# A change to a kernel

A Trainium2 kernel in Tile. Each change is traced through the code before it is run; then its result is given, and at the end why.

## The inputs

From the reference program:

~~~python
D_MODEL = 1024
BATCH = 1
SEQ = 2048
DEPTH = 1
DEC_BATCH = 1
DEC_SEQ = 1024
PAST_LEN = 128
MIX_WIDTH = D_MODEL
FOURIER_WIDTH = MIX_WIDTH // 2
FOURIER_GROUP_DIM = 128
FOURIER_GROUPS = FOURIER_WIDTH // FOURIER_GROUP_DIM
SGU_WIDTH = MIX_WIDTH - FOURIER_WIDTH
SGU_HEAD_DIM = 128
SGU_HEADS = SGU_WIDTH // SGU_HEAD_DIM
CHUNK = 128
IN_COLS = FOURIER_WIDTH + 2 * SGU_WIDTH
D_FF = 2816
CONV_WIDTH = 3
EPS = 1e-6
kernel_name = "fnet_gmlp_hybrid_encoder"
_drawn_inputs = setup_inputs
def setup_inputs(seed: int = 0) -> dict:
    key = jax.random.key(seed)
    ks = jax.random.split(key, 16)
    f32 = jnp.float32
    nrm = lambda k, shp, sc: jax.random.normal(k, shp, f32) * sc
    gain = lambda k, shp: 1.0 + 0.05 * jax.random.normal(k, shp, f32)
    return {
        "x_prompt": jax.random.normal(ks[0], (BATCH, SEQ, D_MODEL), f32),
        "x_sample": jax.random.normal(ks[1], (DEC_BATCH, DEC_SEQ, D_MODEL), f32),
        "pre_mix_norm": gain(ks[2], (DEPTH, D_MODEL)),
        "w_in": nrm(ks[3], (DEPTH, D_MODEL, IN_COLS), D_MODEL ** -0.5),
        "sgu_norm": gain(ks[4], (DEPTH, SGU_HEADS, SGU_HEAD_DIM)),
        "w_spatial": nrm(ks[5], (DEPTH, SGU_HEADS, CHUNK, CHUNK), CHUNK ** -0.5),
        "b_spatial": nrm(ks[6], (DEPTH, SGU_HEADS, CHUNK), 0.02),
        "w_out": nrm(ks[7], (DEPTH, MIX_WIDTH, D_MODEL), MIX_WIDTH ** -0.5),
        "post_mix_norm": gain(ks[8], (DEPTH, D_MODEL)),
        "pre_ffn_norm": gain(ks[9], (DEPTH, D_MODEL)),
        "w_up": nrm(ks[10], (DEPTH, D_MODEL, 2 * D_FF), D_MODEL ** -0.5),
        "conv_w": nrm(ks[11], (DEPTH, CONV_WIDTH, 2 * D_FF), CONV_WIDTH ** -0.5),
        "conv_b": nrm(ks[12], (DEPTH, 2 * D_FF), 0.02),
        "w_down": nrm(ks[13], (DEPTH, D_FF, D_MODEL), D_FF ** -0.5),
        "post_ffn_norm": gain(ks[14], (DEPTH, D_MODEL)),
    }
def setup_inputs(seed=0):
    import zlib
    import numpy as np
    out = dict(_drawn_inputs(seed))
    spreads = {}
    factors = {'b_spatial': 4.877, 'conv_b': 3.523}
    for name, (base, spread) in spreads.items():
        noise = np.random.default_rng([zlib.crc32(name.encode()), seed]).standard_normal(out[name].shape)
        drawn = base * np.exp(spread * noise) if base else spread * noise
        out[name] = __import__('jax').numpy.asarray(drawn.astype(out[name].dtype))
    for name, factor in factors.items():
        out[name] = (out[name] * factor).astype(out[name].dtype)
    return out
~~~

## The kernel

This version passes the check below. Parts that the changes do not touch are left out, as marked.

~~~python
import math
from collections import defaultdict
from contextlib import ExitStack
import numpy as np
import concourse.bass as bass
import concourse.tile as tile
from concourse import mybir
from concourse._compat import with_exitstack
F32 = mybir.dt.float32
F32R = mybir.dt.float32r
I32 = mybir.dt.int32
AF = mybir.ActivationFunctionType
ALU = mybir.AluOpType
D = 1024
FF = 2816
NFT = FF // 128
EPS = 1e-6
NT = 3072
SEQS = (2048, 1024)
TOK0 = (0, 2048)
def _tiles(b, par, kt):
    if b == 0:
        return 4 * par + kt, 8 + 4 * par + kt
    return 16 + 4 * par + kt, 16 + 4 * par + 2 + kt
# ... lines 25 to 31 left out
):
    nc = tc.nc
    U = ctx.enter_context(tc.tile_pool(name="u", bufs=43))
    H = ctx.enter_context(tc.tile_pool(name="h", bufs=14))
    C = ctx.enter_context(tc.tile_pool(name="c", bufs=1))
    S = ctx.enter_context(tc.tile_pool(name="s", bufs=3))
    def unit(name, dt=F32, shape=(128, 1024)):
        return U.tile(list(shape), dt, tag="u", name=name)
    def half(name, dt=F32, shape=(128, 512)):
        return H.tile(list(shape), dt, tag="h", name=name)
    consts = []
    def const(name, src, shape):
        t = C.tile(list(shape), F32, name=name, tag=name)
        consts.append((t, src))
        return t
    def const_load():
        for t, src in consts:
            nc.sync.dma_start(t, src)
        consts.clear()
# ... lines 51 to 66 left out
    power = C.tile([128, 8], F32, name="power")
    nc.gpsimd.memset(power, -0.5)
    class Rsqrt:
        def __init__(self, ss, k, n, name, out=None):
            v = S.tile([128, k], F32, tag=f"nv{k}", name=f"{name}_v")
            self.y = S.tile([128, k], F32, tag=f"ny{k}", name=f"{name}_y") if out is None else out
            nc.gpsimd.tensor_scalar(v, ss, 1.0 / n, EPS, op0=ALU.mult, op1=ALU.add)
            nc.gpsimd.tensor_tensor(self.y, v, power[:, :k], op=ALU.pow)
        def col(self, i):
            return self.y[:, i : i + 1]
    def split(src, h, l, eng=None):
        nc.scalar.copy(h, src)
        (eng or vec).tensor_tensor(l, src, h.bitcast(F32), op=ALU.subtract)
    def split_scaled(src, col, h, l):
        nc.scalar.mul(h, src, col)
        vec.scalar_tensor_tensor(l, src, col, h.bitcast(F32), op0=ALU.mult, op1=ALU.subtract)
    PS = ctx.enter_context(tc.tile_pool(name="ps", bufs=8, space=bass.MemoryType.PSUM))
    def bank(name):
        return PS.tile([128, 512], F32, tag="b", name=name)
    events = defaultdict(list)
    LOAD, PREP, MM, OUT, STORE = range(5)
    def at(slot, order, fn, *args):
        events[slot].append((order, len(events[slot]), fn, args))
    B11, B21, T4, T2, T3, T1, B22 = range(7)
    def right_sums(t1, b11, b12, b21, b22, last=True):
        nc.gpsimd.tensor_tensor(t1, b12, b11, op=ALU.subtract)
        nc.gpsimd.tensor_tensor(b12, b22, b12, op=ALU.subtract)
        nc.gpsimd.tensor_tensor(b11, b12, b11, op=ALU.add)
        if last:
            nc.gpsimd.tensor_tensor(b21, b11, b21, op=ALU.subtract)
    class Stage:
        def __init__(self, name, n, srcs):
            self.name, self.n, self.srcs = name, n, srcs
            self.raw, self.op = {}, [None] * 7
        def load(self, j, parts=(0, 2)):
            for a in parts:
                m = min(2, self.n - a)
                if m > 0:
                    r = unit(f"sr{self.name}{j}{a}", F32, (128, 2, 512))
                    self.srcs(j, a, m, r)
                    self.raw.setdefault(j, []).extend(r[:, i] for i in range(m))
        def prep(self, j, ks=range(4)):
            for k in ks:
                if k >= self.n:
                    return
                r = self.raw[j][k]
                t = unit(f"so{self.name}{j}{k}", F32R, (128, 2, 512))
                nc.scalar.copy(t[:, 0], r)
                eng = vec if k % 2 == 0 or self.name[0] == 'w' or self.name == 'x0' and j in (B11, T2) else nc.gpsimd
                eng.tensor_tensor(t[:, 1], r, t[:, 0].bitcast(F32), op=ALU.subtract)
                self.raw[j][k] = None
                self.op[j] = (self.op[j] or []) + [t]
    class Step:
        POOL = ()
        ORDER = tuple(range(7))
        LEAD = 2
        CHAIN = ()
        def __init__(self, stage, nm):
            self.stage, self.nm, self.n = stage, nm, stage.n
            self.w, self.p = {}, {}
        def load(self):
            self.raw = [unit(f"ra{i}{self.nm}", F32, (128, 8, 128))[:, : 2 * self.n] for i in range(2)]
            self.fetch()
        def sums(self):
            n = self.n
            a11, a12 = self.raw[0][:, :n], self.raw[0][:, n:]
            a21, a22 = self.raw[1][:, :n], self.raw[1][:, n:]
            s1, s2, s3, s4 = (half(f"s{i}{self.nm}", F32, (128, 4, 128))[:, :n] for i in range(4))
            nc.gpsimd.tensor_tensor(s1, a21, a22, op=ALU.add)
            nc.gpsimd.tensor_tensor(s2, s1, a11, op=ALU.subtract)
            nc.gpsimd.tensor_tensor(s3, a11, a21, op=ALU.subtract)
            nc.gpsimd.tensor_tensor(s4, a12, s2, op=ALU.subtract)
            self.left = [a11, a12, a22, s2, s3, s1, s4]
        def prep(self, j):
            if j < 3:
                n = self.n
                src = (self.raw[0][:, :n], self.raw[0][:, n:], self.raw[1][:, n:])[j]
            else:
                src = self.left[j]
            t = unit(f"w{j}{self.nm}", F32R, (128, 2, 4, 128))[:, :, : self.n]
            split(src, t[:, 0], t[:, 1], nc.gpsimd if j in self.POOL else None)
            self.w[j] = t
        def mm(self, j):
            chained = j in self.CHAIN[1:]
            ps = self.p[j] = self.p[self.CHAIN[0]] if chained else bank(f"p{j}{self.nm}")
            w, op, n = self.w.pop(j), self.stage.op[j], self.n
            for k in range(n):
                for a, b in ((0, 0), (0, 1), (1, 0)):
                    nc.tensor.matmul(
                        ps, lhsT=w[:, a, k], rhs=op[k][:, b], start=k == 0 and a + b == 0 and not chained,
                        stop=k == n - 1 and a == 1, skip_group_check=j in self.CHAIN,
                    )
# ... lines 159 to 179 left out
        def quads(self, i):
            return (self.c21, self.c22) if i else (self.c11, self.c12)
    def place(s, step, which=None):
        step.s0, step.by = (s, 1) if which is None else (s + which, 2)
    def pos(step, k):
        return step.s0 + min(k, 0) + step.by * min(max(k, 0), 6) + max(k - 6, 0)
    def steps(step, ahead=2):
        at(pos(step, -6), LOAD, step.load)
        at(pos(step, -ahead), PREP - 0.2, step.sums)
        products(step)
    def products(step):
        for i, j in enumerate(step.ORDER):
            at(pos(step, i) - step.LEAD, PREP, step.prep, j)
            at(pos(step, i), MM, step.mm, j)
            at(pos(step, i), OUT, step.post, j)
    def turnover(s, stage, order=tuple(range(7)), lead=6, span=10):
        for n in range(28):
            j, k = order[n // 4], n % 4
            d = s - lead + n * span // 28
            if k % 2 == 0:
                at(d - 3, LOAD, stage.load, j, (k,))
            at(d, PREP + 0.1, stage.prep, j, (k,))
    rd = const("rd", rdft, [128, 128])
# ... lines 203 to 205 left out
    rall = C.tile([128, 24], F32, name="rall")
# ... lines 207 to 209 left out
    def wft_load(q):
        wft.append(unit(f"wft{q}", F32, (128, 4, 256)))
        nc.sync.dma_start(wft[q], wfT[:, :, q * 256 : q * 256 + 256])
    def ws_load():
        raws["ws"] = half("wsr", F32, (128, 4, 128))
        nc.sync.dma_start(raws["ws"], wsT)
        nc.sync.dma_start(gsg, g_sgu)
    def ws_split():
        split(raws.pop("ws"), wsh, wsl)
# ... lines 219 to 234 left out
    def wf_store():
        for e in range(2):
            for i in range(4):
                nc.sync.dma_start(wf_d[e, i], wf[e][i].bitcast(F32).rearrange("p k n -> p (k n)"))
    def wf_reload(i):
        for e in range(2):
            wf[e][i] = unit(f"wg{e}{i}", F32R, (128, 2, 512))
            nc.sync.dma_start(wf[e][i].bitcast(F32).rearrange("p k n -> p (k n)"), wf_d[e, i])
    stats = {}
    class Stat:
        def __init__(self, pr):
            self.pr, self.xc = pr, []
            stats[pr] = self
        def load(self):
            for j in range(2):
                t = unit(f"xc{self.pr}{j}")
                nc.sync.dma_start(t, xc[2 * self.pr + j])
                self.xc.append(t)
        def scale(self):
            pr = self.pr
            ss = S.tile([128, 2], F32, tag="ss1", name=f"ss1_{pr}")
            for j in range(2):
                nc.scalar.activation(self.xc[j], self.xc[j], AF.Square, accum_out=ss[:, j : j + 1])
            self.ss = ss
        def root(self):
            pr = self.pr
            self.r = Rsqrt(self.ss, 2, D, f"r1_{pr}", out=rall[:, 2 * pr : 2 * pr + 2])
    class Fourier:
        def __init__(self, n):
            self.n = n
        def load(self):
            self.xr = unit(f"xT{self.n}")
            nc.sync.dma_start(self.xr, xT[self.n])
        def prep(self):
            self.h, self.l = unit(f"xh{self.n}", F32R), unit(f"xl{self.n}", F32R)
            split(self.xr, self.h, self.l)
        def mm(self, ks=range(8)):
            if ks[0] == 0:
                self.pz = bank(f"pz{self.n}")
            for k in ks:
                xs = slice(k * 128, (k + 1) * 128)
                for a, e in ((self.h, 0), (self.h, 1), (self.l, 0)):
                    nc.tensor.matmul(
                        self.pz, lhsT=a[:, xs], rhs=wf[e][k // 2][:, k % 2],
                        start=k == 0 and a is self.h and e == 0, stop=k == 7 and a is self.l,
                    )
        def out(self):
            self.zt = half(f"z{self.n}")
            vec.tensor_scalar(self.zt, self.pz, stats[self.n // 2].r.col(self.n % 2), None, op0=ALU.mult)
        def store(self):
            nc.sync.dma_start(z_d[self.n], self.zt)
    class Heads(Stage):
        def load(self, q):
            a, b = q % 2, q // 2
            ts = [unit(f"wr{q}{i}", F32, (128, 2, 512)) for i in range(2)]
            for i, t in enumerate(ts):
                k = 4 * a + 2 * i
                nc.sync.dma_start(t, wuv[k : k + 2, :, 1 - b].rearrange("k p n -> p k n"))
            raws["uv", q] = ts
        def scale(self, q):
            for k in range(4):
                t = raws["uv", q][k // 2][:, k % 2]
                vec.tensor_scalar(t, t, gpre[:, 4 * (q % 2) + k : 4 * (q % 2) + k + 1], None, op0=ALU.mult)
        def sums(self, i):
            b11, b21, b12, b22 = (raws["uv", q][i] for q in range(4))
            t1 = unit(f"wt1{i}", F32, (128, 2, 512))
            right_sums(t1, b11, b12, b21, b22)
            for j, t in ((T4, b21), (T2, b11), (T3, b12), (T1, t1), (B22, b22)):
                self.raw.setdefault(j, []).extend([t[:, 0], t[:, 1]])
        def prep_first(self, j):
            q = (B11, B21).index(j)
            self.raw[j] = [t[:, e] for t in raws["uv", q] for e in range(2)]
            self.prep(j)
    class Gate(Step):
        def __init__(self, stage, pr):
            super().__init__(stage, f"g{pr}")
            self.pr = pr
        def fetch(self):
            for i in range(2):
                nc.sync.dma_start(self.raw[i].rearrange("p k n -> p (k n)"), xT[2 * self.pr + i])
# ... lines 315 to 333 left out
        def gelu(self, t, j):
            nc.scalar.activation(t[:, j], t[:, j], AF.Gelu_apprx_tanh, scale=stats[self.pr].r.col(j))
        def vout(self, j):
            if j == 0:
                self.vs = S.tile([128, 8], F32, tag="vs", name=f"vs{self.nm}")
            self.gelu(self.v2, j)
            sq = half(f"sq{self.nm}{j}")
            for hd in range(4):
                cs = slice(hd * 128, (hd + 1) * 128)
                nc.scalar.activation(
                    sq[:, cs], self.v2[:, j, cs], AF.Square, accum_out=self.vs[:, 4 * j + hd : 4 * j + hd + 1]
                )
        def uout(self, j):
            self.gelu(self.u2, j)
        def vscale(self):
            self.rv = Rsqrt(self.vs, 8, 128, f"rv{self.nm}")
        def vnorm(self, j):
            v2 = self.v2
            for hd in range(4):
                cs = slice(hd * 128, (hd + 1) * 128)
                vec.scalar_tensor_tensor(
                    v2[:, j, cs], v2[:, j, cs], self.rv.col(4 * j + hd), gsg[:, cs], op0=ALU.mult, op1=ALU.mult
                )
        def vsplit(self):
            self.vh = unit(f"vh{self.nm}", F32R, (128, 2, 512))
            self.vl = unit(f"vl{self.nm}", F32R, (128, 2, 512))
            split(self.v2, self.vh, self.vl)
        def spatial(self):
            self.sv = []
            for hp in range(2):
                sv = bank(f"sv{self.nm}{hp}")
                for e in range(2):
                    hd = 2 * hp + e
                    cs = slice(hd * 128, (hd + 1) * 128)
                    o = sv[:, e * 256 : (e + 1) * 256]
                    nc.tensor.matmul(o, lhsT=wsh[:, hd], rhs=self.vh[:, :, cs], start=True, stop=False)
                    nc.tensor.matmul(o, lhsT=wsh[:, hd], rhs=self.vl[:, :, cs], start=False, stop=False)
                    nc.tensor.matmul(o, lhsT=wsl[:, hd], rhs=self.vh[:, :, cs], start=False, stop=True)
                self.sv.append(sv)
        def gate(self):
            for hd in range(4):
                cs = slice(hd * 128, (hd + 1) * 128)
                e = hd % 2
                vec.scalar_tensor_tensor(
                    self.u2[:, :, cs],
                    self.sv[hd // 2][:, e * 256 : (e + 1) * 256].rearrange("p (j c) -> p j c", j=2),
                    bsp[:, hd : hd + 1], self.u2[:, :, cs], op0=ALU.add, op1=ALU.mult,
                )
# ... lines 382 to 398 left out
        def turned(self):
            self.gT = unit(f"gT{self.nm}", F32, (128, 4, 2, 128))
            for j in range(2):
                off = 64 * ((1 - j) if self.mir else j)
                vec.tensor_copy(
                    self.gT[:, :, :, off : off + 64],
                    self.pt[j].rearrange("p (h e c) -> p h e c", h=4, e=2),
                )
# ... lines 407 to 420 left out
    NB = 12
    SB, SA = NB, NB + 7 * 12
# ... lines 423 to 446 left out
    def fourier_events(s, f):
        if s > 1:
            at(s - 2, LOAD if s > 2 else MM + 0.1, f.load)
        if s > 0:
            if s > 1:
                at(s - 1, PREP, f.prep)
            at(s, MM, f.mm)
        at(s, OUT, f.out)
        at(s + 3, STORE, f.store)
    at(0, MM, begin)
    for n in range(24):
        fourier_events(n if n < NB else SA + n - NB, fourier[n])
    for pr in range(12):
        if 0 < 2 * pr < NB:
            at(2 * pr - 2, LOAD if pr > 1 else MM + 0.1, stats[pr].load)
            at(2 * pr - 1, PREP + 0.3, stats[pr].scale)
            at(2 * pr - 1, OUT + 0.5, stats[pr].root)
    at(10, STORE, wf_store)
    for q, s in enumerate((1, 2, 3, 4)):
        at(s, LOAD + 0.5, heads.load, q)
        at(s + 2, PREP + 0.5, heads.scale, q)
    at(4, PREP + 0.6, heads.prep_first, B11)
# ... lines 469 to 471 left out
    for j, s in ((T4, 9), (T2, 10), (T3, 11), (T1, 12), (B22, 13)):
        at(s, PREP + 0.6, heads.prep, j)
    at(7, LOAD + 0.5, ws_load)
    at(9, PREP + 0.5, ws_split)
    for i in range(4):
        at(SA - 6 + i, LOAD, wf_reload, i)
    for pr in range(12):
        s = SB + 7 * pr
# ... lines 480 to 482 left out
        if 2 * pr >= NB:
            at(s - 5, LOAD, stats[pr].load)
            at(s - 3, OUT + 0.5, stats[pr].scale)
            at(s - 2, OUT + 0.5, stats[pr].root)
# ... lines 487 to 497 left out
        at(s + 15, OUT + 0.5, g.turned)
        at(s + 16, STORE, g.gstore)
    gpm = None
    pmt = C.tile([128, 2], F32R, name="pmt")
    WP, WQ, WG, W4 = [], [], [], []
    def pm_load():
        nonlocal gpm
        gpm = unit("gpm")
        nc.sync.dma_start(gpm, g_pm)
        pmr = S.tile([128, 2], F32, tag="pmr", bufs=1, name="pmr")
        nc.sync.dma_start(pmr, pm)
        vec.tensor_copy(pmt, pmr)
    def wg_load(i):
        raws["g", i] = unit(f"wgr{i}")
        nc.sync.dma_start(raws["g", i], wg[i])
    def wg_split(i):
        h, l = unit(f"wgh{i}", F32R), unit(f"wgl{i}", F32R)
        split(raws.pop(("g", i)), h, l)
        WG.append((h, l, 128))
    def wf_load(key, i, s1, s2):
        n = s1.shape[0]
        a, b = unit(f"w{key}a{i}"), unit(f"w{key}b{i}")
        nc.sync.dma_start(a[:n], s1)
        nc.sync.dma_start(b[:n], s2)
        raws[key, i] = (a, b, n)
    def wf_split(key, i, op, to):
        a, b, n = raws.pop((key, i))
        nc.gpsimd.tensor_tensor(a[:n], a[:n], b[:n], op=op)
        h, l = unit(f"w{key}h{i}", F32R), unit(f"w{key}l{i}", F32R)
        split(a[:n], h[:n], l[:n])
        to.append((h, l, n))
    def w4_load():
        a, b = unit("w4a"), unit("w4b")
        for q in range(3):
            nc.sync.dma_start(a[32 * q : 32 * q + 32], w14)
            nc.sync.dma_start(b[32 * q : 32 * q + 32], w24)
        raws["4"] = (a, b)
    def w4_split():
        a, b = raws.pop("4")
        nc.gpsimd.tensor_tensor(a[:96], a[:96], b[:96], op=ALU.add)
        h = unit("w4h", F32R)
        nc.scalar.copy(h[:96], a[:96])
        vec.tensor_sub(h[64:96], a[64:96], h[64:96].bitcast(F32))
        W4.append(h)
    def product(o0, o1, aparts, wparts, first=True, last=True, chain=False):
        n_last = len(aparts) - 1
        for i, ((ah, al), (w_h, w_l, n)) in enumerate(zip(aparts, wparts)):
            for a, w, st, sp in (
                (ah, w_h, first and i == 0, False), (ah, w_l, False, False), (al, w_h, False, last and i == n_last)
            ):
                for c, o in ((0, o0), (1, o1)):
                    nc.tensor.matmul(
                        o, lhsT=a, rhs=w[:n, c * 512 : (c + 1) * 512], start=st, stop=sp, skip_group_check=chain
                    )
    OFFS = (0, 128, 260, 384)
    p4z = [C.tile([128, 96], F32, name=f"p4z{i}") for i in range(2)]
    for t in p4z:
        vec.memset(t, 0.0)
    GROUPS = [(0, 3), (6, 4), (14, 4)]
    KPAIRS = [(k0 + i, k0 + n + i) for k0, n in GROUPS for i in range(n)]
    def wd_load(i):
        ka, kb = KPAIRS[i]
        bs = [half(f"wd{i}{q}") for q in range(4)]
        for q in range(4):
            c = (q % 2) * 512
            nc.sync.dma_start(bs[q], wd[(ka, kb)[q // 2], :, c : c + 512])
        raws["wd", i] = bs
    def wd_sums(i, n):
        bs = raws["wd", i]
        if n == 0:
            bs.append(half(f"wt{i}"))
        b11, b12, b21, b22, t1 = bs
        out, x, y, op = (
            (t1, b12, b11, ALU.subtract), (b12, b22, b12, ALU.subtract),
            (b11, b12, b11, ALU.add), (b21, b21, b11, ALU.subtract),
        )[n]
        nc.gpsimd.tensor_tensor(out, x, y, op=op)
    def wd_store(i):
        b11, b12, b21, _, t1 = raws.pop(("wd", i))
        for q, t in enumerate((t1, b11, b12, b21)):
            nc.sync.dma_start(wo_d[q, i], t)
    class Side:
        def __init__(self, b, par):
            self.b, self.par, self.n = b, par, SEQS[b] // 256
            self.zz, self.hl = {}, {}
        def load(self, st):
            zz = unit(f"zz{self.b}{self.par}{st}", F32, (128, 2, 512))
            c0 = (0, 16)[self.b] + st
            nc.sync.dma_start(zz[:, 0], z_d[c0])
            nc.sync.dma_start(zz[:, 1], z_d[c0 + self.n])
            self.zz[st] = zz
        def prep(self, sts):
            for st in sts:
                zz = self.zz[st]
                vec.tensor_tensor(zz[:, 0], zz[:, 0], zz[:, 1], op=(ALU.add, ALU.subtract)[self.par])
            for st in sts:
                hl = unit(f"ehl{self.b}{self.par}{st}", F32R, (128, 2, 512))
                split(self.zz.pop(st)[:, 0], hl[:, 0], hl[:, 1])
                self.hl[st] = (hl[:, 0], hl[:, 1])
    class Mix:
        def __init__(self, i, side, kt):
            self.i, self.side, self.kt = i, side, kt
            self.b, self.par, self.n = side.b, side.par, side.n
            self.nm = f"{self.b}{self.par}{kt}"
            self.tiles = _tiles(self.b, self.par, kt)
            self.special = self.par == 0 and kt == 0
            self.raw, self.th, self.tl = {}, {}, {}
            self.g, self.xr, self.e, self.t1 = {}, {}, {}, {}
        def tload(self, cs):
            t = unit(f"tr{self.nm}{cs}", F32, (128, 8, 128))[:, : self.n]
            nc.sync.dma_start(t, (tab0, tab1)[self.b][cs, self.par, self.kt])
            self.raw[cs] = t
        def tprep(self, cs):
            self.th[cs] = unit(f"th{self.nm}{cs}", F32R, (128, 8, 128))[:, : self.n]
            self.tl[cs] = unit(f"tl{self.nm}{cs}", F32R, (128, 8, 128))[:, : self.n]
            split(self.raw.pop(cs), self.th[cs], self.tl[cs])
        def dft(self):
            pq = bank(f"pq{self.nm}")
            for cs, (c0, c1) in enumerate(((0, 260), (260, 512))):
                for st in range(self.n):
                    h, l = self.side.hl[st]
                    for w, e, a, z in (
                        (self.th[cs], h, st == 0, False),
                        (self.th[cs], l, False, False),
                        (self.tl[cs], h, False, st == self.n - 1),
                    ):
                        nc.tensor.matmul(pq[:, c0:c1], lhsT=w[:, st], rhs=e[:, c0:c1], start=a, stop=z)
            self.pq = pq
        def dft_out(self):
            self.pqs = half(f"pqs{self.nm}")
            nc.scalar.copy(self.pqs, self.pq)
            self.p4 = p4z[self.i % 2]
            vec.tensor_copy(
                self.p4.rearrange("p (q c) -> p q c", q=3)[:, :, 0:4],
                self.pq[:, 256:260].unsqueeze(1).broadcast_to([128, 3, 4]),
            )
        def turn(self):
            self.pT, self.pT4 = bank(f"pT{self.nm}"), bank(f"pT4{self.nm}")
            for q, o in enumerate(OFFS):
                nc.tensor.transpose(self.pT[:, q * 128 : (q + 1) * 128], self.pqs[:, o : o + 128], idt)
            nc.tensor.transpose(self.pT4[:96, 0:128], self.p4, idt)
        def turned(self):
            ph, pl = half(f"ph{self.nm}", F32R), half(f"pl{self.nm}", F32R)
            pT = self.pT
            split(pT, ph, pl)
            q4 = S.tile([96, 128], F32R, tag="q4", bufs=2, name=f"q4{self.nm}")
            nc.scalar.copy(q4, self.pT4[:96, 0:128])
            vec.tensor_sub(q4[32:64], self.pT4[32:64, 0:128], q4[32:64].bitcast(F32))
            cut = [(ph[:, q * 128 : (q + 1) * 128], pl[:, q * 128 : (q + 1) * 128]) for q in range(4)]
            self.P, self.Q = cut[:2], cut[2:]
            self.q4 = q4
        def even(self):
            self.x = [bank(f"x{c}{self.nm}") for c in range(2)]
            product(*self.x, self.P, WP, last=False)
            for c in range(2):
                nc.tensor.matmul(
                    self.x[c], lhsT=self.q4, rhs=W4[0][:96, c * 512 : (c + 1) * 512], start=False, stop=True
                )
        def even_out(self):
            self.es = unit(f"es{self.nm}", F32, (128, 2, 512))
            for c in range(2):
                nc.scalar.copy(self.es[:, c], self.x[c])
        def odd(self):
            self.o = [bank(f"o{c}{self.nm}") for c in range(2)]
            product(*self.o, self.Q, WQ, chain=True)
        def odd_out(self):
            self.ds = self.es
            self.es = unit(f"em{self.nm}", F32, (128, 2, 512))
            for c in range(2):
                vec.tensor_sub(self.es[:, c], self.ds[:, c], self.o[c])
            if self.special:
                for c in range(2):
                    vec.tensor_copy(self.es[0:1, c], self.mid[c][0:1])
        def centre(self):
            psp = self.psp = bank(f"psp{self.nm}")
            for st in range(self.n):
                for e in range(2):
                    nc.tensor.matmul(
                        psp[:2, 0:260], lhsT=pmt, rhs=self.side.hl[st][e][:, 0:260],
                        start=st == 0 and e == 0, stop=st == self.n - 1 and e == 1,
                    )
        def centre_out(self):
            sc = 1.0 / math.sqrt(SEQS[self.b])
            row = self.row = S.tile([2, 352], F32, tag="row", bufs=1, name=f"row{self.nm}")
            nc.gpsimd.memset(row, 0.0)
            nc.scalar.mul(row[:, 0:256], self.psp[:2, 0:256], sc)
            for q in range(3):
                nc.scalar.mul(row[:, 256 + 32 * q : 260 + 32 * q], self.psp[:2, 256:260], sc)
        def centre_turn(self):
            pst = self.pst = bank(f"pst{self.nm}")
            for q, (o, w) in enumerate(((0, 128), (128, 128), (256, 96))):
                nc.tensor.transpose(pst[:w, 2 * q : 2 * q + 2], self.row[:, o : o + w], idt[:2, :2])
        def centre_turned(self):
            nm, pst = self.nm, self.pst
            h = S.tile([128, 4], F32R, tag="sph", bufs=1, name=f"sph{nm}")
            l = S.tile([128, 4], F32R, tag="spl", bufs=1, name=f"spl{nm}")
            q4 = S.tile([96, 2], F32R, tag="sq4", bufs=1, name=f"sq4{nm}")
            split(pst[:, 0:4], h, l)
            nc.scalar.copy(q4, pst[:96, 4:6])
            vec.tensor_sub(q4[32:64], pst[32:64, 4:6], q4[32:64].bitcast(F32))
            self.sp = (h, l, q4)
        def centre_mm(self):
            h, l, q4 = self.sp
            self.mid = [bank(f"mid{c}{self.nm}") for c in range(2)]
            mid = [m[:2] for m in self.mid]
            product(*mid, [(h[:, 2 * q : 2 * q + 2], l[:, 2 * q : 2 * q + 2]) for q in range(2)], WP, last=False)
            for c in range(2):
                nc.tensor.matmul(mid[c], lhsT=q4, rhs=W4[0][:96, c * 512 : (c + 1) * 512], start=False, stop=True)
        def load(self):
            for i in range(2):
                t = self.tiles[i]
                gr = half(f"gr{self.nm}{i}", F32, (128, 4, 128))
                nc.sync.dma_start(gr, gT_d[:, :, t * 128 : (t + 1) * 128])
                self.g[i] = gr
        def xload(self):
            for i in range(2):
                xr = unit(f"xr{self.nm}{i}")
                nc.sync.dma_start(xr, x_po[self.tiles[i]])
                self.xr[i] = xr
        def gprep(self, i):
            gh = half(f"gh{self.nm}{i}", F32R, (128, 4, 128))
            gl = half(f"gl{self.nm}{i}", F32R, (128, 4, 128))
            split(self.g[i], gh, gl)
            self.g[i] = [(gh[:, h], gl[:, h]) for h in range(4)]
        def direct(self):
            product(*self.o, self.g[0], WG, first=False, chain=True)
        def direct_out(self):
            for c in range(2):
                vec.tensor_add(self.ds[:, c], self.ds[:, c], self.o[c])
        def mirrored(self):
            self.m = [bank(f"m{c}{self.nm}") for c in range(2)]
            product(*self.m, self.g[1], WG)
        def mirrored_out(self):
            for c in range(2):
                vec.tensor_add(self.es[:, c], self.es[:, c], self.m[c])
        def norm(self):
            nm = self.nm
            ss = S.tile([128, 2], F32, tag="ss2", name=f"ss2{nm}")
            scr = unit(f"scr{nm}", F32, (128, 2, 512))
            self.x1 = [self.ds.rearrange("p c n -> p (c n)"), self.es.rearrange("p c n -> p (c n)")]
            scr = scr.rearrange("p c n -> p (c n)")
            for i in (1, 0):
                nc.scalar.activation(scr, self.x1[i], AF.Square, accum_out=ss[:, i : i + 1])
            self.ss2 = ss
        def rs2(self):
            self.r2 = Rsqrt(self.ss2, 2, D, f"r2{self.nm}")
        def residual(self):
            for i in (1, 0):
                m = self.x1[i]
                vec.scalar_tensor_tensor(m, m, self.r2.col(i), gpm, op0=ALU.mult, op1=ALU.mult)
                nc.gpsimd.tensor_tensor(m, m, self.xr[i], op=ALU.add)
        def squares(self):
            ss3 = self.ss3 = S.tile([128, 2], F32, tag="ss3", name=f"ss3{self.nm}")
            for i in (1, 0):
                nc.scalar.activation(self.xr[i], self.x1[i], AF.Square, accum_out=ss3[:, i : i + 1])
        def rs3(self):
            self.r3 = Rsqrt(self.ss3, 2, D, f"r3{self.nm}")
        def norm2(self):
            for i in (1, 0):
                nc.scalar.mul(self.xr[i], self.x1[i], self.r3.col(i))
        def xagain(self, i):
            self.xr[i] = unit(f"xa{self.nm}{i}")
            nc.sync.dma_start(self.xr[i], x1_d[self.tiles[i]])
        def squares_again(self, i):
            ss3 = self.ss3 = S.tile([128, 2], F32, tag="ss3", name=f"ss3{self.nm}{i}")
            for c in range(2):
                sq = half(f"sqa{self.nm}{i}{c}")
                nc.scalar.activation(
                    sq, self.xr[i][:, c * 512 : c * 512 + 512], AF.Square, accum_out=ss3[:, c : c + 1]
                )
        def rs_again(self, i):
            vec.tensor_add(self.ss3[:, 0:1], self.ss3[:, 0:1], self.ss3[:, 1:2])
            self.r3 = Rsqrt(self.ss3[:, 0:1], 1, D, f"r3{self.nm}{i}")
        def norm_again(self, i):
            nc.scalar.mul(self.xr[i], self.xr[i], self.r3.col(0))
        def x1store(self):
            for j in range(2):
                nc.sync.dma_start(x1_d[self.tiles[j]], self.x1[j])
        def hturn(self, j):
            hT = unit(f"hT{self.nm}{j}", F32, (128, 8, 128))
            for c in range(2):
                pt = bank(f"ht{self.nm}{j}{c}")
                for q in range(4):
                    o = c * 512 + q * 128
                    nc.tensor.transpose(pt[:, q * 128 : (q + 1) * 128], self.xr[j][:, o : o + 128], idt)
                for q in range(4):
                    k = 4 * c + q
                    src = pt[:, q * 128 : (q + 1) * 128]
                    if c == 0:
                        nc.scalar.mul(hT[:, k], src, gpf[:, k : k + 1])
                    else:
                        vec.tensor_scalar(hT[:, k], src, gpf[:, k : k + 1], None, op0=ALU.mult)
            self.xr[j] = hT
        def place(self, j, op):
            t = self.tiles[j]
            return xo_d[t // 8, op, :, :, (t % 4) * 128 : (t % 4) * 128 + 128]
        def hstore(self, j):
            if self.par == 0:
                nc.sync.dma_start(self.place(j, B11), self.xr[j][:, 0:4])
                nc.sync.dma_start(self.place(j, B21), self.xr[j][:, 4:8])
            else:
                nc.sync.dma_start(self.place(j, B22), self.xr[j][:, 4:8])
        def eload(self, j):
            e = unit(f"he{self.nm}{j}", F32, (128, 8, 128))
            nc.sync.dma_start(e[:, 0:4], self.place(j, B11))
            nc.sync.dma_start(e[:, 4:8], self.place(j, B21))
            self.e[j] = e
        def sums(self, j):
            t1 = half(f"t1{self.nm}{j}", F32, (128, 4, 128))
            e, o = self.e[j], self.xr[j]
            right_sums(t1, e[:, 0:4], o[:, 0:4], e[:, 4:8], o[:, 4:8], False)
            self.t1[j] = t1
        def sums_last(self, j):
            e = self.e[j]
            vec.tensor_sub(e[:, 4:8], e[:, 0:4], e[:, 4:8])
        def tstore(self, j):
            e, o = self.e[j], self.xr[j]
            for op, src in ((T1, self.t1[j]), (T3, o[:, 0:4]), (T2, e[:, 0:4]), (T4, e[:, 4:8])):
                nc.sync.dma_start(self.place(j, op), src)
    B1 = SA + 24 - NB + 2
    sides = {(b, par): Side(b, par) for b in range(2) for par in range(2)}
    mixes = []
    for (b, par), side in sides.items():
        s0 = B1 + 4 * len(mixes)
        for kt in range(SEQS[b] // 512):
            mixes.append(Mix(len(mixes), side, kt))
        parts = [[st for st in range(side.n) if 3 * st // side.n == k] for k in range(3)]
        for k, sts in enumerate(parts):
            for st in sts:
                at(s0 - 6 + k, LOAD, side.load, st)
            at(s0 - 5 + k, PREP - 0.5, side.prep, sts)
    w14 = w1p[256:288]
    w24 = w2p[256:288]
    at(B1 - 10, LOAD, pm_load)
    for i in range(2):
        at(B1 - 8 + i, LOAD, wf_load, "p", i, w1p[i * 128 : i * 128 + 128], w2p[i * 128 : i * 128 + 128])
        at(B1 - 8 + i, PREP, wf_split, "p", i, ALU.add, WP)
        at(B1 - 8 + i, LOAD, wf_load, "q", i, w2q[i * 128 : i * 128 + 128], w1q[i * 128 : i * 128 + 128])
        at(B1 - 8 + i, PREP, wf_split, "q", i, ALU.subtract, WQ)
    at(B1 - 8, LOAD, w4_load)
    at(B1 - 4, PREP, w4_split)
    for i in range(4):
        at(B1 - 3 + i // 2, LOAD, wg_load, i)
        at(B1, PREP, wg_split, i)
    def together(*fns):
        for f in fns:
            f()
    LATE = B1 + 83
    for i, m in enumerate(mixes):
        s = B1 + 4 * i
        for cs in range(2):
            at(s - 6 + cs, LOAD, m.tload, cs)
            at(s - 4 + cs, PREP, m.tprep, cs)
        at(s - 2, MM, m.dft)
        at(s - 2, OUT, m.dft_out)
        at(s - 1, MM, m.turn)
        at(s - 1, OUT, m.turned)
        at(s - 3, LOAD, m.load)
        at(s - 1, OUT - 0.5, m.gprep, 1)
        at(s, MM, m.even)
        at(s, OUT, m.even_out)
        if m.special:
            at(s - 2, MM, m.centre)
            at(s - 2, OUT, m.centre_out)
            at(s - 1, MM, m.centre_turn)
            at(s - 1, OUT, m.centre_turned)
            at(s, MM, m.centre_mm)
        at(s + 1, LOAD, m.xload)
        at(s + 1, PREP, m.mirrored)
        at(s + 1, PREP - 0.5, m.odd)
        at(s + 1, OUT, m.odd_out)
        at(s + 1, PREP, m.gprep, 0)
        at(s + 2, OUT + 0.5, m.mirrored_out)
        at(s + 3, MM - 0.5, m.direct)
        at(s + 3, MM, m.direct_out)
        at(s + 3 + 4 * (i == 11), OUT + 0.7, m.norm)
        at(s + 4 + 6 * (i == 11), PREP - 0.1, m.rs2)
        at(s + 4 + 6 * (i == 11), OUT + 0.5, m.residual)
        at(s + 7 + 6 * (i == 11), STORE, m.x1store)
        if i < 10:
            at(s + 5, OUT + 0.5, m.squares)
            at(s + 6, PREP - 0.1, m.rs3)
            at(s + 6, OUT + 0.6, m.norm2)
            t = (s + 7, s + 7)
        else:
            t = (LATE + 56 * (i - 10), LATE + 28 + 56 * (i - 10))
            for j in range(2):
                at(t[j] - 9, LOAD, m.xagain, j)
                at(t[j] - 6, OUT + 0.5, m.squares_again, j)
                at(t[j] - 5, OUT + 0.5, m.rs_again, j)
                at(t[j] - 2, PREP, m.norm_again, j)
        for j in range(2):
            at(t[j], OUT + 0.5, m.hturn, j)
            at(t[j] + 2, STORE, m.hstore, j)
            if m.par == 1:
                at(t[j] + (2 if i < 10 else 7), LOAD, m.eload, j)
                at(t[j] + (3 + j if i < 10 else 8), OUT + 0.8, m.sums, j)
                at(t[j] + (5 + j if i < 10 else 10), PREP + 0.8, m.sums_last, j)
                at(t[j] + (6 + j if i < 10 else 11), STORE, m.tstore, j)
    halo = C.tile([128, 2 * NFT], F32, name="halo")
    part = C.tile([128, 2 * NFT], F32, name="part")
    fix = C.tile([128, 2 * NFT], F32, name="fix")
    class Up(Step):
        POOL = (4,)
        ORDER = (B11, T2, T3, T1, T4, B22, B21)
        def __init__(self, stage, blk, ft):
            super().__init__(stage, f"u{blk}_{ft}")
            self.blk, self.ft, self.t, self.src = blk, ft, {}, {}
            self.LEAD = 3 if blk else 2
            if blk:
                self.POOL = (T3, T4, B21)
        def fetch(self):
            for i in range(2):
                nc.sync.dma_start(self.raw[i].rearrange("p k n -> p (k n)"), w_up[i * NFT + self.ft])
        def sstore(self):
            for j in range(3, 7):
                nc.sync.dma_start(ws_d[self.ft, j - 3], self.left[j].rearrange("p k n -> p (k n)"))
        def load_left(self, j):
            t = self.src[j] = half(f"a{j}{self.nm}", F32, (128, 4, 128))
            c = 512 * (j > 0)
            src = w_up[(j == 2) * NFT + self.ft, :, c : c + 512] if j < 3 else ws_d[self.ft, j - 3]
            nc.sync.dma_start(t.rearrange("p k n -> p (k n)"), src)
        def prep(self, j):
            if self.blk == 0:
                return super().prep(j)
            t = unit(f"w{j}{self.nm}", F32R, (128, 2, 4, 128))
            split(self.src.pop(j), t[:, 0], t[:, 1], nc.gpsimd if j in self.POOL else None)
            self.w[j] = t
        def post(self, j):
            p = self.p
            if j == B11:
                self.u = half(f"u{self.nm}")
                nc.scalar.copy(self.u, p[j])
            elif j == T2:
                self.v = half(f"v{self.nm}")
                vec.tensor_add(self.v, self.u, p[j])
            elif j == T3:
                self.r = half(f"r{self.nm}")
                vec.tensor_add(self.r, self.v, p[j])
            elif j == T1:
                self.c22 = p[j]
                vec.tensor_add(self.v, self.v, p[j])
                vec.tensor_add(p[j], self.r, p[j])
            elif j == T4:
                self.c21 = p[j]
                vec.tensor_sub(p[j], self.r, p[j])
            elif j == B22:
                self.c12 = p[j]
                vec.tensor_add(p[j], self.v, p[j])
            else:
                self.c11 = p[j]
                vec.tensor_add(p[j], self.u, p[j])
        def centre(self, gu):
            ti = gu * NFT + self.ft
            t = self.t[gu] = unit(f"t{gu}{self.nm}", F32, (128, 2, 512))
            for i, p in enumerate(self.quads(gu)):
                nc.scalar.activation(t[:, i], p, AF.Identity, bias=cbt[:, ti : ti + 1], scale=cwt[:, ti, 1:2])
                if self.blk == 0 and i == 1:
                    nc.scalar.copy(halo[:, ti : ti + 1], p[:, 511:512])
        def taps(self, gu, which):
            blk, ti = self.blk, gu * NFT + self.ft
            e, o = self.quads(gu)
            te, to = self.t[gu][:, 0], self.t[gu][:, 1]
            w0, w2 = cwt[:, ti, 0:1], cwt[:, ti, 2:3]
            one = slice(ti, ti + 1)
            def add(d, a, w):
                vec.scalar_tensor_tensor(d, a, w, d, op0=ALU.mult, op1=ALU.add)
            if blk == 0 and which == 0:
                add(te, o, w2)
                add(te[:, 1:512], o[:, 0:511], w0)
            elif blk == 0:
                add(to, e, w0)
                add(to[:, 0:511], e[:, 1:512], w2)
                vec.tensor_copy(part[:, one], to[:, 511:512])
            elif blk == 1 and which == 0:
                add(te[:, 1:512], o[:, 1:512], w0)
                add(te[:, 1:512], o[:, 0:511], w2)
                add(te[:, 0:1], o[:, 511:512], w2)
                add(te[:, 0:1], halo[:, one], w0)
            elif blk == 1:
                add(to[:, 1:512], e[:, 1:512], w2)
                add(to[:, 0:511], e[:, 1:512], w0)
                add(to[:, 511:512], e[:, 0:1], w0)
                vec.scalar_tensor_tensor(
                    fix[:, one], e[:, 0:1], w2, part[:, one], op0=ALU.mult, op1=ALU.add
                )
            elif which == 0:
                add(te[:, 0:256], o[:, 0:256], w2)
                add(te[:, 1:257], o[:, 0:256], w0)
                add(te[:, 257:512], o[:, 257:512], w0)
                add(te[:, 257:512], o[:, 256:511], w2)
                add(te[:, 256:257], o[:, 511:512], w2)
            else:
                add(to[:, 0:256], e[:, 0:256], w0)
                add(to[:, 0:256], e[:, 1:257], w2)
                add(to[:, 257:512], e[:, 257:512], w2)
                add(to[:, 256:511], e[:, 257:512], w0)
                add(to[:, 511:512], e[:, 256:257], w0)
        def gate(self):
            ga = self.t[0]
            nc.scalar.activation(ga, ga, AF.Gelu_apprx_tanh)
            nc.gpsimd.tensor_tensor(ga, ga, self.t[1], op=ALU.mult)
        def store(self):
            c0 = self.blk * 1024
            nc.sync.dma_start(g_d[:, self.ft, c0 : c0 + 1024], self.t[0].rearrange("p c n -> p (c n)"))
    def last_token():
        nc.scalar.activation(fix[:, 0:NFT], fix[:, 0:NFT], AF.Gelu_apprx_tanh)
        vec.tensor_mul(fix[:, 0:NFT], fix[:, 0:NFT], fix[:, NFT : 2 * NFT])
    def last_token_store():
        nc.sync.dma_start(g_d[:, :, 1023], fix[:, 0:NFT])
    s = B1 + 4 * len(mixes)
    for blk in range(3):
        def x_src(j, a, m, dst, blk=blk):
            nc.sync.dma_start(dst[:, :m], xo_d[blk, j, :, a : a + m])
        stage = Stage(f"x{blk}", 4, x_src)
        if blk == 1:
            for i in range(NFT // 2):
                d = s + 10 + 12 * i
                at(d, LOAD, wd_load, i)
                for n in range(4):
                    at(d + 3 + 2 * n, PREP, wd_sums, i, n)
                at(d + 11, STORE, wd_store, i)
        if blk:
            turnover(s, stage, Up.ORDER, 12, 22)
        else:
            for i, j in enumerate(Up.ORDER):
                d = s + max(2 * i - 3, -2)
                at(d - 1 - (i > 0), LOAD, stage.load, j)
                at(d, PREP - 0.3, stage.prep, j)
        for ft in range(NFT):
            u = Up(stage, blk, ft)
            pair = ft < 2 or ft > NFT - 3
            place(s - 7 * (ft % 2) if pair else s, u, ft % 2 if pair else None)
            first = blk == 0 and ft < 2
            if first:
                u.POOL = ()
                at(u.s0 - 2, LOAD, u.load)
                at(u.s0 - 2, PREP - 0.2, u.sums)
                products(u)
            elif blk == 0:
                steps(u, 3)
            else:
                for i, j in enumerate(u.ORDER):
                    at(pos(u, i) - 6, LOAD, u.load_left, j)
                products(u)
            if blk == 0:
                at(u.s0 + (4 if pair else 2), STORE, u.sstore)
            at(pos(u, 4), OUT + 0.1, u.centre, 1)
            at(pos(u, 4) + 1, OUT + 0.2, u.taps, 1, 0)
            at(pos(u, 4) + 2, OUT + 0.2, u.taps, 1, 1)
            at(pos(u, 6), OUT + 0.1, u.centre, 0)
            at(pos(u, 7), OUT + 0.2, u.taps, 0, 0)
            at(pos(u, 8), OUT + 0.6, u.taps, 0, 1)
            at(pos(u, 10), OUT + 0.3, u.gate)
            at(pos(u, 12), STORE, u.store)
            s += 7
        if blk == 1:
            at(s + 5, OUT + 0.5, last_token)
            at(s + 6, STORE, last_token_store)
    gpo = None
    def po_load():
        nonlocal gpo
        gpo = unit("gpo")
        nc.sync.dma_start(gpo, g_po)
    class Down(Step):
        ORDER = (B11, B21, T2, T1, T3, B22, T4)
        CHAIN = (B11, T2, T3, T4)
        def __init__(self, stage, q, tp):
            super().__init__(stage, f"d{q}_{tp}")
            self.q, self.tp = q, tp
            self.k0 = GROUPS[q][0]
            self.closing = q == 2 and tp > 9
        def fetch(self):
            for i in range(2):
                t = 2 * self.tp + i
                nc.sync.dma_start(
                    self.raw[i], g_d[:, self.k0 : self.k0 + 2 * self.n, t * 128 : (t + 1) * 128]
                )
        def cstore(self):
            for i in range(2):
                for h in range(2):
                    nc.sync.dma_start(c_d[2 * self.tp + i, :, h], self.c[i][h])
        def cload(self):
            self.c = []
            for i in range(2):
                c = unit(f"c{i}{self.nm}", F32, (128, 2, 512))
                nc.sync.dma_start(c, c_d[2 * self.tp + i])
                self.c.append(c)
# ... lines 1086 to 1099 left out
        def cstore2(self, i):
            nc.sync.dma_start(c_d[2 * self.tp + i], self.c[i])
        def squares(self):
            ss = self.ss = S.tile([128, 2], F32, tag="ss4", name=f"ss4{self.nm}")
            self.x1 = [unit(f"x1{i}{self.nm}", F32, (128, 2, 512)) for i in range(2)]
            for i in (1, 0):
                nc.scalar.activation(self.x1[i], self.c[i], AF.Square, accum_out=ss[:, i : i + 1])
        def xload(self):
            for i in (1, 0):
                nc.sync.dma_start(self.x1[i].rearrange("p c n -> p (c n)"), x1_d[2 * self.tp + i])
        def scale(self):
            self.r = Rsqrt(self.ss, 2, D, f"r4{self.nm}")
        def closing_load(self):
            self.sq = [half(f"sq{i}{self.nm}") for i in range(2)]
            self.x1 = [unit(f"x1{i}{self.nm}", F32, (128, 2, 512)) for i in range(2)]
            self.ss = S.tile([128, 4], F32, tag="ssl", bufs=1, name="ssl")
            self.xload()
        def square(self, i, h):
            c, one = self.c[i][:, h], slice(2 * h + i, 2 * h + i + 1)
            nc.scalar.activation(self.sq[h], c, AF.Square, accum_out=self.ss[:, one])
            nc.gpsimd.tensor_tensor(c, c, gpo[:, h * 512 : h * 512 + 512], op=ALU.mult)
        def closing_out(self):
            ss = self.ss[:, 0:2]
            vec.tensor_add(ss, ss, self.ss[:, 2:4])
            r = Rsqrt(ss, 2, D, "rl")
            c = self.c[1][:, 0]
            nc.scalar.mul(c, c, r.col(1))
            nc.gpsimd.tensor_tensor(c, c, self.x1[1][:, 0], op=ALU.add)
            for i, h in ((0, 0), (1, 1), (0, 1)):
                c = self.c[i][:, h]
                vec.scalar_tensor_tensor(c, c, r.col(i), self.x1[i][:, h], op0=ALU.mult, op1=ALU.add)
            for i, h in ((0, 0), (1, 1), (1, 0), (0, 1)):
                nc.sync.dma_start(y[2 * self.tp + i, :, h * 512 : h * 512 + 512], self.c[i][:, h])
        def yout(self, i):
            cf = self.c[i].rearrange("p c n -> p (c n)")
            vec.scalar_tensor_tensor(cf, cf, self.r.col(i), gpo, op0=ALU.mult, op1=ALU.mult)
            nc.gpsimd.tensor_tensor(self.c[i], self.c[i], self.x1[i], op=ALU.add)
        def ystore(self, i):
            nc.sync.dma_start(y[2 * self.tp + i], self.c[i].rearrange("p c n -> p (c n)"))
    for q in range(3):
        def w_src(j, a, m, dst, q=q):
            k0, n = GROUPS[q]
            kk = KPAIRS.index((k0, k0 + n)) + a
            if j in (B11, B21, B22):
                k = k0 + a + (0 if j == B11 else n)
                c = 512 if j == B22 else 0
                src = wd[k : k + m, :, c : c + 512]
            else:
                src = wo_d[(T1, T2, T3, T4).index(j), kk : kk + m]
            nc.sync.dma_start(dst[:, :m], src.rearrange("k p n -> p k n"))
        stage = Stage(f"w{q}", GROUPS[q][1], w_src)
        turnover(s, stage, Down.ORDER, *((14, 18), (16, 20), (7, 11))[q])
        if q == 2:
            at(s - 2, LOAD, po_load)
        for tp in range(12):
            d = Down(stage, q, tp)
            place(s, d)
            steps(d, 3)
            if q == 0:
                at(s + 8, STORE, d.cstore)
                s += 7
                continue
            at(s - 2, LOAD, d.cload)
            if q == 1:
                at(s + 8, STORE, d.cstore2, 0)
                at(s + 8, STORE, d.cstore2, 1)
            elif tp == 11:
                at(s + 1, LOAD, d.closing_load)
                at(s + 2, OUT + 0.1, d.square, 0, 0)
                at(s + 4, OUT + 0.1, d.square, 1, 1)
# ... lines 1170 to 1172 left out
            else:
                e = 3 if d.closing else 0
                at(s + 10 - e, MM, d.squares)
                at(s + 11 - e, LOAD, d.xload)
                at(s + 11 - e, PREP + 0.5, d.scale)
                at(s + 12 - e, PREP + 0.5, d.yout, 1)
                at(s + 14 - e, OUT + 0.3, d.yout, 0)
                at(s + 14 - e, STORE, d.ystore, 1)
                at(s + 15 - e, STORE, d.ystore, 0)
            s += 7
    with tc.manual_schedule():
        for slot in sorted(events):
            for _, _, fn, args in sorted(events[slot], key=lambda e: e[:2]):
                fn(*args)
def _po(s):
    q = s // 4
    m = np.arange(q)
    em = s - 2 * m
    em[0] = s // 2
    ed, od, om = 2 * m, 2 * m + 1, s - 1 - 2 * m
    return [ed, od, em, om] if s == 2048 else [ed, em, od, om]
_PO = np.concatenate([np.concatenate(_po(2048)), 2048 + np.concatenate(_po(1024))])
_SLOT = np.concatenate([np.arange(0, 128, 2), np.arange(1, 128, 2)])
def _tables(s):
    st = s // 256
    pos = (128 * np.arange(st)[:, None] + _SLOT[None, :]).reshape(-1)
    out = np.empty((2, 2, s // 512, 128, st, 128), np.float32)
    for par in range(2):
        for kt in range(s // 512):
            k1 = 2 * (128 * kt + np.arange(128)) + par
            ang = 2 * np.pi * ((pos[:, None] * k1[None, :]) % s) / s
            for cs, f in enumerate((np.cos, np.sin)):
                v = f(ang) / np.sqrt(s)
                out[cs, par, kt] = v.reshape(st, 128, 128).transpose(1, 0, 2)
    return out
# ... lines 1208 to 1235 left out
    def qrows(w):
        w = w.reshape(252, D)
        return np.concatenate([w[:128], pad(4), w[128:]])
# ... lines 1239 to 1262 left out
_NAMES = [
# ... lines 1264 to 1267 left out
def kernel(**inputs):
# ... lines 1269 to 1273 left out
    args = [
        nc.dram_tensor(n, arrays[n].shape, mybir.dt.from_np(arrays[n].dtype), kind="ExternalInput").ap()
        for n in _NAMES
    ]
    y = nc.dram_tensor("y", (24, 128, D), F32, kind="ExternalOutput").ap()
# ... lines 1279 to 1286 left out
~~~

## The check

Each version is built for the chip and then run in the instruction-level simulator with its race detector on. The run must end, and the outputs must be finite and agree with the reference within bounds. A version can fail by a data race, a semaphore race, a deadlock, NaN or inf, wrong values, a read of memory that it has not written, or a refusal by the build. The simulator fills memory that was never written with NaN and refuses most reads of bytes that still belong to an earlier tile. Tile gives a tile its slot at its first write; tiles of one tag take their slots in the order in which the code first writes them, while other ready work may be reordered; a deadlock over slots is found when the kernel is built.

## Change 1, to the kernel above

~~~diff
--- before.py
+++ after.py
@@ -862,7 +862,8 @@
             at(s - 1, MM, m.centre_turn)
             at(s - 1, OUT, m.centre_turned)
             at(s, MM, m.centre_mm)
-        at(s + 1, LOAD, m.xload)
+        n = s + 3 if i < 10 else B1 + 62 + 6 * (i - 10)
+        at(s + 1 if i < 10 else n - 1, LOAD, m.xload)
         at(s + 1, PREP, m.mirrored)
         at(s + 1, PREP - 0.5, m.odd)
         at(s + 1, OUT, m.odd_out)
@@ -870,10 +871,10 @@
         at(s + 2, OUT + 0.5, m.mirrored_out)
         at(s + 3, MM - 0.5, m.direct)
         at(s + 3, MM, m.direct_out)
-        at(s + 3 + 4 * (i == 11), OUT + 0.7, m.norm)
-        at(s + 4 + 6 * (i == 11), PREP - 0.1, m.rs2)
-        at(s + 4 + 6 * (i == 11), OUT + 0.5, m.residual)
-        at(s + 7 + 6 * (i == 11), STORE, m.x1store)
+        at(n, OUT + 0.7, m.norm)
+        at(n + 1, PREP - 0.1, m.rs2)
+        at(n + 1, OUT + 0.5, m.residual)
+        at(n + 4, STORE, m.x1store)
         if i < 10:
             at(s + 5, OUT + 0.5, m.squares)
             at(s + 6, PREP - 0.1, m.rs3)
~~~

### Trace

1. Hunks.
 - Hunk 1 adds `n = s + 3 if i < 10 else B1 + 62 + 6 * (i - 10)`. It moves `m.xload` (two "u" units) to `n - 1` for mixes 10 and 11.
 - Hunk 2 moves `norm` (one "u" scratch, `ss2`), `rs2`, `residual` and `x1store` to n, n+1, n+1 and n+4. Shapes and operands are unchanged.

2. Slots. `NB = 12` and `SA = 96`, so B1 = 110. For i < 10, n = s+3, and all five events keep their old slots.
 - Mix 10 (s = B1+40): norm moves from B1+43 to B1+62, and the store from B1+47 to B1+66.
 - Mix 11 (s = B1+44): norm moves from B1+51 to B1+68, and the store from B1+57 to B1+72.
 - The Up phase starts at z = B1+48. Relative to z, mix 10 has xload 13, norm 14, residual 15, store 18; mix 11 has 19, 20, 21, 24.

3. Does any reader of x1 now run ahead of its store? `xagain` is at t-9 with `LATE = B1 + 83`, so B1+74 for mix 10 against its store at B1+66. Mix 11 reads first at B1+130 against B1+72. Written before read; closed.

4. Does the new `n` leak? The lambda-free `at` calls pass values at once, and later functions bind their own `n`. `product` unpacks its own too. Closed.

5. Are the values the same? `ds` and `es` are last changed by `direct_out` (s+3) and `mirrored_out` (s+2). Both precede the new norm. `xr` is loaded one slot before its use. The arithmetic is unchanged.

6. Lifetimes remain: U has `bufs=43`. `ds` and `es` of both mixes (4 units) and `gpm` (1) now live into Up. Do they fit?
 - Block 0's stage keeps 7 operands × 4 tiles = 28 units. Its last prep is at z+9, and its last use is by the final feature tiles.
 - WP, WQ, WG and W4 have their last uses by z-1, and are gone.

7. Up tiles. ft0 has s0 = z, ft1 has s0 = z+1, both step 2.
 - ft0: t[1] lives 8..16 (gate at `pos(u, 10)` = 16), t[0] lives 12..18.
 - ft1: t[1] lives 9..17, t[0] lives 13..19.
 - ft2, s0 = 14: raw loads at 8. raw[1] is held to prep T4 at 16, raw[0] to prep B21 at 18. The w tiles are made at 12, 13, 14, ... and consumed two slots later.
 - ft3, s0 = 21: its two raws load at 15.

8. Counts in code order.
 - z+9, fourth stage prep: 28 + 1 stage raw + 1 + 1 + 2 raws + 2 w + 1 t + 5 = 41.
 - z+10: 28 + 4 raws + 3 w + 2 t + 5 = 42.
 - z+13 after xload and prep: 28 + 2 + 3 + 3 + 5 + 2 = 43. After the matmul frees one, ft1's t[0] brings it back to 43.
 - z+14 prep: 28 + 2 + 3 + 4 + 5 + 2 = 44.
 - z+15 prep: 28 + 4 + 3 + 4 + 5 + 2 = 46. The old placement has 39 here.

9. Is an excess harmless, because other engines free slots? Let TensorE run ahead: the matmuls of slots 14, 15 and 16 consume w12, w13 and w14. That admits w14, then `scr`, then ft3's two raws. The live set is then 28 + 2 + 2 + 4 t + 4 x + gpm + 2 xr = 43, with no w left. The next first write in tag order is ft2's T1 operand, made at z+15 by `split`: a ScalarE copy, then a VectorE subtract.

10. What could free a slot for it?
 - `xr` goes with `residual` at z+15, OUT+0.5: its VectorE operation is written after that subtract, and its GpSimd add needs that result.
 - ft0's t[1] goes with `gate` at z+16, whose Gelu is a ScalarE instruction written after the blocked copy.
 - ft2's raw[1] goes with the T4 prep, a later "u" tile.
 - `x1store` needs the residual; gpm waits for mix 11.
 The Trainium skill's PSUM page says ScalarE and VectorE queues are strict FIFO. In the written order, every release sits behind the blocked copy or subtract. That is a cycle unless the build moves later work ahead on one engine, and the events are issued under `tc.manual_schedule()`.

11. PSUM: the moved functions take no bank. `ss2` has three buffers and few live users. GpSimd's add uses SBUF only. Nothing fails there.

12. Weighing: values and DRAM order hold. The fault met first is slot exhaustion in tag "u" around z+14 to z+15, three units over 43, with releases behind the waiting copy. The forecast is a deadlock found at build; the doubt is how freely ready work may be reordered there.

Verdict before the run: it deadlocks (chance of passing: 23 in 100).

### Result

The version deadlocked.

~~~text
DeadlockException: Deadlock detected!
Tile w5u0_2_7339 (needed by I-7340, InstTensorCopy from kernel.py::78) is waiting for a slot of tag 'u' of pool 'u' (bufs=43); all of that tag's slots are held by em110_6628, em111_6837, es110_6568, es111_6782, gpm_3383, ra0u0_2_7146, ra0u0_3_7331, ra1u0_2_7147, ra1u0_3_7332, sox000_6848, sox001_6851, sox002_6854, sox003_6857, sox010_7171, sox011_7174, sox012_7177, sox013_7180, sox020_7060, sox021_7063, sox022_7066, sox023_7069, sox030_6881, sox031_6884, sox032_6887, sox033_6890, sox040_6952, sox041_6955, sox042_6958, sox043_6961, sox050_7004, sox051_7007, sox052_7010, sox053_7013, sox060_7116 [cut]
If the tiles on a line above must be live at the same time, raise bufs= for their tag or give some of them another tag.
  line 1280, in kernel: with tile.TileContext(nc) as tc:
~~~

## Trying a fix

Step 9 found it: `w5u0_2` is the T1 operand of ft2, first written by I-7340, `split`'s copy, at z+15. The printed holders include `em110`, `es110`, `em111`, `es111` and `gpm`, all five of its carried units; the list is cut. Mix 10's pair must leave earlier.

~~~diff
--- before.py
+++ after.py
@@ -863,5 +863,5 @@
             at(s - 1, OUT, m.centre_turned)
             at(s, MM, m.centre_mm)
-        n = s + 3 if i < 10 else B1 + 62 + 6 * (i - 10)
+        n = s + 3 if i < 10 else B1 + 51 + 17 * (i - 10)
         at(s + 1 if i < 10 else n - 1, LOAD, m.xload)
         at(s + 1, PREP, m.mirrored)
~~~

Mix 10 now loads at z+2, normalises at z+3 and stores at z+7, where code order needs at most about 39 units. Mix 11 keeps n = B1+68. Only its pair and `gpm` cross z+15, which then needs 28 + 4 + 3 + 4 + 3 = 42 of 43. At z+20 the count is near 40. Both stores still precede `xagain`. The remaining risk is a late release at the 42-unit peak. Chance of passing: 88 in 100.

The patched version passed the check.

The pass confirms that storing mix 10 at z+7 relieves the shortage, so the patch cures the fault; the patched version was not run on a chip. The forecast's 42 units at z+15 is the code's count, which a pass does not measure. Mix 10 gives up part of the delay: its `norm` moves from B1+62 to B1+51, still eight slots after its original B1+43. Mix 11 keeps the change's slots.

## Why change 1 failed

A slot of tag `u` returns only after the last use of its tile. The events are issued under `tc.manual_schedule()`, so a release written behind a blocked first write on ScalarE or VectorE cannot pass it. Before the change, the x1 pair of mix 10 was stored at z-1 and that of mix 11 at z+9, and `gpm` was last read by mix 11's `residual` at z+6, so none of the five units was still held at z+14 and z+15.

On a chip. The build stops while the instructions are being ordered, so no program exists and nothing reaches a chip.

The trace in hindsight. The forecast was right. Steps 9 and 10 decided it: they named the blocked tile, the full tag and the releases behind its split. Step 5 is false in "`xr` is loaded one slot before its use": `xload` is at n-1 and `residual` at n+1, two slots. Nothing rested on it. The result settles step 12's doubt about how freely work may be reordered: not enough to escape here.

To carry over. When events that release tiles are moved into a later phase, count the tag there with every already runnable consumer finished; if it is still full, check whether each release waits for the blocked first write: through its data, through the tag's order of first writes, or, under `tc.manual_schedule()`, by being written behind it on the same engine.
